# A change to a kernel

A Trainium2 kernel in raw Bass. Each change is traced through the code before it is run; then its result is given, and at the end why.

## The inputs

From the reference program:

~~~python
D_MODEL = 1024
BATCH = 1
SEQ = 512
DEPTH = 2
DEC_BATCH = 1
DEC_SEQ = 64
PAST_LEN = 256
CHUNK = 64
MLA_HEADS = 8
MLA_Q_RANK = 384
MLA_KV_RANK = 256
MLA_NOPE = 64
MLA_ROPE = 32
MLA_V = 64
MLA_SCALE = (MLA_NOPE + MLA_ROPE) ** -0.5
RET_HEADS = 4
RET_DK = 64
RET_DV = 128
BAND_HEADS = 8
BAND_HD = 64
BAND_PREV_CHUNKS = 8
BAND_WINDOW = BAND_PREV_CHUNKS * CHUNK
MAX_REL = 128
MEM_LEN = 256
MEM_HEADS = 4
MEM_HD = 128
D_FF = 4 * D_MODEL
N_BRANCH = 3
ROPE_THETA = 10000.0
EPS = 1e-6
Q_BLOCK = 128
NEG_INF = -1e30
IN_SIZES = (MLA_Q_RANK, MLA_KV_RANK, MLA_ROPE,
            RET_HEADS * RET_DK, RET_HEADS * RET_DK, RET_HEADS * RET_DV, RET_HEADS * RET_DV,
            BAND_HEADS * BAND_HD, BAND_HEADS * BAND_HD, BAND_HEADS * BAND_HD,
            N_BRANCH * D_MODEL)
IN_WIDTH = sum(IN_SIZES)
kernel_name = 'hybrid_mla_retention_band_stream_step'
~~~

The reference program's inputs, by name, type and shape:

~~~text
x_prompt: float32 [1, 512, 1024]
x_sample: float32 [1, 64, 1024]
cache_mla_ckv: float32 [2, 1, 256, 256]
cache_mla_kpe: float32 [2, 1, 256, 32]
state_ret: float32 [2, 1, 4, 64, 128]
cache_band_k: float32 [2, 1, 256, 8, 64]
cache_band_v: float32 [2, 1, 256, 8, 64]
cache_mem_k: float32 [2, 1, 256, 4, 128]
cache_mem_v: float32 [2, 1, 256, 4, 128]
mem_prompt: float32 [1, 256, 1024]
g_pre_mix: float32 [2, 1024]
w_in: float32 [2, 1024, 6816]
g_mla_q: float32 [2, 384]
w_mla_uq: float32 [2, 384, 8, 96]
g_mla_kv: float32 [2, 256]
w_mla_ukv: float32 [2, 256, 8, 128]
g_ret_gn: float32 [2, 512]
band_rel_bias: float32 [2, 8, 257]
w_br_a: float32 [2, 512, 1024]
w_br_b: float32 [2, 512, 1024]
w_br_c: float32 [2, 512, 1024]
b_gate: float32 [2, 3072]
w_out: float32 [2, 1024, 1024]
g_post_mix: float32 [2, 1024]
g_pre_mem: float32 [2, 1024]
g_mem: float32 [2, 1024]
w_mem_q: float32 [2, 1024, 4, 128]
w_mem_k: float32 [2, 1024, 4, 128]
w_mem_v: float32 [2, 1024, 4, 128]
w_mem_o: float32 [2, 4, 128, 1024]
g_post_mem: float32 [2, 1024]
g_pre_ff: float32 [2, 1024]
w_up: float32 [2, 1024, 4096]
w_down: float32 [2, 4096, 1024]
g_post_ff: float32 [2, 1024]
~~~

## The kernel

This version passes the check below. Parts that the changes do not touch are left out, as marked.

~~~python
from contextlib import ExitStack
import numpy as np
import concourse.bass as bass
from concourse import mybir
F32 = mybir.dt.float32
F32R = mybir.dt.float32r
ALU = mybir.AluOpType
ACT = mybir.ActivationFunctionType
AX_X = mybir.AxisListType.X
P = 128
DEPTH = 2
D = 1024
SEQ, DEC, PAST, MEM = 512, 64, 256, 256
NT = SEQ + DEC
HALF = NT // 2
KEYS = NT + PAST
KT = D // P
MLA_HEADS, NOPE, ROPE, MLA_V = 8, 64, 32, 64
QK = NOPE + ROPE
QR, CR = 384 // P, 256 // P
RET_HEADS, RET_DK, RET_DV = 4, 64, 128
BAND_HEADS, BAND_HD = 8, 64
MEM_HEADS, MEM_HD = 4, 128
FF = 4 * D
FF_CHUNKS = FF // D
OT = 512 // P
CHUNK = 64
EPS = 1e-6
NEG = -1e30
U_MLA_IN = QR + CR + 1
U_BRANCH = KT + KT // 2
U_RET = 2 * (2 + 2 * 2)
U_BAND = 4 * 3
U_MEM = MEM_HEADS * 3
U_FF = 2 * FF // P
_UNITS = U_MLA_IN + MLA_HEADS + 3 * U_BRANCH + U_RET + U_BAND + KT + U_MEM + KT // 2 + U_FF
UNITS = (_UNITS + 3) // 4 * 4
SPARE = UNITS - _UNITS
RING, RAW = 4, 2
LEAD = RING
GAINS = {}
# ... lines 42 to 47 left out
NGAIN = _c
CONST = {}
# ... lines 50 to 55 left out
NCONST = _c
Q_TILES = [(i * P, (0, (i + 1) * P), [(j * P, P, j) for j in range(i + 1)]) for i in range(SEQ // P)]
Q_TILES.append((NT - P, (SEQ, DEC + PAST), [(DEC, P, 4), (DEC + P, P, 5), (0, DEC, 6)]))
MEM_TILES = [(i * P, (0, MEM), [(0, P, 0), (P, P, 1)]) for i in range(SEQ // P)]
MEM_TILES.append((NT - P, (MEM, MEM), [(0, P, 2), (P, P, 3)]))
NQ = len(Q_TILES)
V_TOKENS = [(i * P, P, i) for i in range(SEQ // P)]
ITEMS = (MLA_HEADS + BAND_HEADS + MEM_HEADS) * NQ
I_BAND = MLA_HEADS * NQ
I_MEM = I_BAND + BAND_HEADS * NQ
def out_tokens(tiles, i):
    t0 = tiles[i][0]
    return (t0, t0 + P, 0) if i < NQ - 1 else (SEQ, NT, P - DEC)
def plan(groups, per_group, offsets):
    at = {-1: [(0, step) for step in range(len(offsets))]}
    for g in range(1, groups):
        for step, off in enumerate(offsets):
            assert off < per_group - 2
            at.setdefault((g - 1) * per_group + off, []).append((g, step))
    return at
PLAN_MLA = plan(MLA_HEADS, NQ, (-1, 0, 1, 2))
PLAN_BAND = plan(BAND_HEADS // 2, 2 * NQ, (1, 3, 5, 7))
PLAN_MEM = plan(MEM_HEADS, NQ, (-1, 0, 1, 2))
MEM_FIRST = 3
PLAN_MEM[-1] = PLAN_MEM[-1][MEM_FIRST:]
HALVES = [(0, HALF, 0), (512, HALF, HALF)]
JOBS = 250
GATES = 3 * KT + RET_HEADS
REQS = 12 + RET_HEADS
READY = 27
ROUNDS = 21
ROOTS = 9 + RET_HEADS
SQUARES = 7 * KT + QR + CR
STORES = 2 + 2 * 2 + 2 * (BAND_HEADS // 2) + 2 * MEM_HEADS
LAYER_LOADS = 5
RET_LOADS = 2
DVE_PHASES = 4
AHEAD = dict(sq=KT, ask=KT // 2, rounded=KT // 2, done=1)
def build(nc, x_in, mem_in, w_in, ckv_in, kpe_in, state_in, bandk_in, bandv_in, memk_in, memv_in,
          bias_in, gain_in, gain_x_in, const_in, rope_in, y_out, ckv_out, kpe_out, retp_out, rets_out,
          bandk_out, bandv_out, memk_out, memv_out):
    with ExitStack() as ctx:
        def sb(name, cols, dt=F32):
            return ctx.enter_context(nc.sbuf_tensor(name, [P, cols], dt))
        def bank(name, n):
            return ctx.enter_context(nc.psum_tensor(name, [P, 512 * n], F32))
        def sem(name):
            return ctx.enter_context(nc.semaphore(name))
        def tiles(ap, k):
            return ap.rearrange("p (k n) -> p k n", k=k)
        x_sb = sb("x", KT * NT)
        m_sb = sb("m", KT * NT)
        tmp_sb = sb("tmp", 2 * NT)
        rstd = sb("rstd", NT)
        q_sb = sb("q", 2 * NT)
        k_sb = sb("k", 2 * KEYS)
        v_sb = sb("v", 2 * 7 * P)
        probs_sb = sb("probs", 3 * 512)
        prob_sb, probT = probs_sb[:, 0:2 * 512], probs_sb[:, 2 * 512:3 * 512]
        bias_sb = sb("bias", 2 * 512)
        cs_sb = sb("cs", 2 * NT)
        const = sb("const", NCONST)
        gain = sb("gain", NGAIN)
        gain_x = sb("gain_x", KT)
        rstd_m = sb("rstd_m", MEM)
        rstd2 = sb("rstd2", NT)
        small = sb("small", 16)
        raw = sb("raw", RAW * D)
        w_hi = sb("w_hi", RING * D, F32R)
        w_lo = sb("w_lo", RING * D, F32R)
        arena = sb("arena", 3 * KT * NT + 2 * QR * NT + 2 * CR * KEYS, F32R)
        X, M = tiles(x_sb[:, :], KT), tiles(m_sb[:, :], KT)
        TMP, Q, K = tiles(tmp_sb[:, :], 2), tiles(q_sb[:, :], 2), tiles(k_sb[:, :], 2)
        V = v_sb[:, :].rearrange("p (s t n) -> p s t n", s=2, t=7)
        PROB, BIAS = tiles(prob_sb, 2), tiles(bias_sb[:, :], 2)
        COS, SIN = cs_sb[:, 0:NT], cs_sb[:, NT:2 * NT]
        SQ = Q
        RTMP = bias_sb[:, 0:NT]
        rstd_c = TMP[:, 1]
        MEM_RAW = tiles(bias_sb[:, :], 4)
        UPD = tiles(probs_sb[:, 0:2 * NT], 2)
        vT = tmp_sb[:, 0:KEYS]
        RAWS = tiles(raw[:, :], RAW)
        WHI, WLO = tiles(w_hi[:, :], RING), tiles(w_lo[:, :], RING)
        ZQ = tiles(m_sb[:, 0:QR * NT], QR)
        CKV = tiles(m_sb[:, QR * NT:QR * NT + CR * KEYS], CR)
        ST = tiles(k_sb[:, KEYS:KEYS + 6 * P], 6)
        KW = V[:, 1]
        QX = Q[:, 1]
        U0, O0, Z0 = 0, 2 * KT * NT, 3 * KT * NT
        def region(start, k, n):
            return tiles(arena[:, start:start + k * n], k)
        U_HL = region(U0, KT, NT), region(U0 + KT * NT, KT, NT)
        O_HL = region(O0, OT, NT), region(O0 + OT * NT, OT, NT)
        ZQ_HL = region(Z0 - 0, QR, NT), region(Z0 + QR * NT, QR, NT)
        CKV_HL = region(Z0 + 2 * QR * NT, CR, KEYS), region(Z0 + 2 * QR * NT + CR * KEYS, CR, KEYS)
        H_HL = region(O0, KT, NT), region(Z0, KT, NT)
        MEM_HL = region(Z0, KT, MEM), region(Z0 + KT * MEM, KT, MEM)
        job_ps = [bank(f"job{i}", 2) for i in range(2)]
        scores_ps = bank("scores", 2)
        score_ps = [scores_ps[:, i * 512:(i + 1) * 512] for i in range(2)]
        turn_ps = bank("turn", 1)
        out_ps = bank("outp", 1)
        def halves(ap):
            return ap.rearrange("p (b n) -> p b n", b=2)
        def job_halves(s, p0=0, p1=P):
            return halves(job_ps[s][p0:p1, :])[:, :, 0:HALF]
        def cst(name, i=0, w=1, p0=0, p1=P):
            return const[p0:p1, CONST[name] + i:CONST[name] + i + w]
        def g_col(name, i):
            if name == "next":
                return gain_x[:, i:i + 1]
            return gain[:, GAINS[name] + i:GAINS[name] + i + 1]
        IDENT = cst("ident", 0, P)
        ONES = cst("ones", 0, P)
# ... lines 171 to 178 left out
        score_done, negmax, exp_done, probs = sem("score_done"), sem("negmax"), sem("exp_done"), sem("probs")
# ... lines 180 to 189 left out
        def counts(*names):
            return {k: AHEAD.get(k, 0) for k in names}
        block = ctx.enter_context(nc.Block())
        @block.tensor
        def _(pe):
# ... lines 195 to 198 left out
            def add_squares(k, kt, pieces=HALVES):
                for po, nn, so in pieces:
                    mm = pe.matmul(scores_ps[:, po:po + nn], ONES, SQ[:, k % 2, so:so + nn],
                                   start=(k == 0), stop=(k == kt - 1))
                mm.then_inc(sq_used, 1)
            for k in range(KT):
                pe.wait_ge(sq_ready, k + 1)
                add_squares(k, KT)
            with pe.Fori(0, DEPTH) as l:
                n = counts("job", "unit", "sq", "ready", "item")
                at = dict(job=0, unit=0)
                def slot():
                    pe.wait_ge(job_free, l * JOBS + at["job"] + n["job"] + 1)
                    n["job"] += 1
                    return job_ps[(n["job"] - 1) % 2]
                def evicted(but=0):
                    pe.wait_ge(job_free, l * JOBS + at["job"] + n["job"] - but + 2)
                def settle():
                    pe.sem_inc(settled[0], 1)
                def wait_ready():
                    n["ready"] += 1
                    pe.wait_ge(ready, l * READY + n["ready"])
                def unit():
                    pe.wait_ge(lo_done, l * UNITS + at["unit"] + n["unit"] + 3)
                    s = n["unit"] % RING
                    n["unit"] += 1
                    return s
                def stat(k, kt, pieces=HALVES):
                    n["sq"] += 1
                    pe.wait_ge(sq_ready, l * SQUARES + n["sq"])
                    add_squares(k, kt, pieces)
                def project(s, kt, hl, at_col=0, step=P, m=P, pieces=HALVES, each_ready=False, stats=False):
                    ps = slot()
                    for k in range(kt):
# ... lines 233 to 237 left out
                        for w, x in ((WHI, hl[0]), (WHI, hl[1]), (WLO, hl[0])):
                            for po, nn, so in pieces:
                                mm = pe.matmul(ps[0:m, po:po + nn], w[:, s, c:c + m], x[:, k, so:so + nn],
                                               start=(k == 0 and w is WHI and x is hl[0]),
                                               stop=(k == kt - 1 and w is WLO))
                    mm.then_inc(job_done, 1)
                def plain(lhsT, rhs, m=P, pieces=HALVES):
                    ps = slot()
                    for po, nn, so in pieces:
                        mm = pe.matmul(ps[0:m, po:po + nn], lhsT, rhs[:, so:so + nn], start=True, stop=True)
                    mm.then_inc(job_done, 1)
                def turn_values(toks):
                    evicted()
                    ps = slot()
                    for c, w, t in toks:
                        o = (t // 4) * 512 + (t % 4) * P
                        mm = pe.transpose(ps[0:w, o:o + P], vT[:, c:c + w], IDENT)
                    mm.then_inc(job_done, 1)
                def scores(i, head):
                    t0, (c, w), _ = head["tiles"][i]
                    r0, r1 = head["rows"]
                    it = n["item"]
                    s = it % 2
                    pe.wait_ge(probs, l * ITEMS + it + 1)
                    chunked = head["mask"] and i < NQ - 1
                    mm = pe.matmul(score_ps[s][:, 0:w], Q[r0:r1, head["q"], t0:t0 + P], K[r0:r1, head["k"], c:c + w],
                                   start=True, stop=not chunked)
                    if chunked:
                        mm = pe.matmul(score_ps[s][:, w - P:w], cst("first", 0, P, 0, 1), cst("neg", 0, P, 0, 1),
                                       start=False, stop=True)
                    mm.then_inc(score_done, 1)
                    n["item"] += 1
                def turn(it, i, head):
                    pe.wait_ge(probs, l * ITEMS + it + 3)
                    pe.wait_ge(turned, l * ITEMS + it + 1)
                    for j, (c, w, _) in enumerate(head["tiles"][i][2]):
                        mm = pe.transpose(turn_ps[0:w, j * P:(j + 1) * P], PROB[:, it % 2, c:c + w], IDENT)
                    mm.then_inc(turn_done, 1)
                def weigh(it, i, head):
                    kts = head["tiles"][i][2]
                    pe.wait_ge(turned, l * ITEMS + it + 2)
                    pe.wait_ge(out_free, l * ITEMS + it + 1)
                    v0, v1, o0 = head["v"]
                    for j, (c, w, t) in enumerate(kts):
                        mm = pe.matmul(out_ps[o0:o0 + v1 - v0, 0:P], V[0:w, head["vs"], t, v0:v1],
                                       probT[0:w, j * P:(j + 1) * P], start=(j == 0), stop=(j == len(kts) - 1))
                    mm.then_inc(out_done, 1)
                def attend(heads, steps, when):
                    flat = [(h, i) for h in heads for i in range(NQ)]
                    base = n["item"]
                    groups = [steps(g) for g in range(1 + max(g for w in when.values() for g, _ in w))]
                    for g, step in when[-1]:
                        groups[g][step]()
                    evicted()
                    for h, i in flat[:2]:
                        scores(i, h)
                    for j in range(len(flat) + 1):
                        if j:
                            weigh(base + j - 1, flat[j - 1][1], flat[j - 1][0])
                        if j < len(flat):
                            turn(base + j, flat[j][1], flat[j][0])
                        if j + 2 < len(flat):
                            if flat[j + 2][1] == 0:
                                evicted()
                            scores(flat[j + 2][1], flat[j + 2][0])
                        for g, step in when.get(j, ()):
                            groups[g][step]()
                    pe.wait_ge(out_free, l * ITEMS + n["item"] + 1)
                def branch(after=None):
                    for e2 in range(KT // 2):
                        for e in range(2):
                            project(unit(), KT, U_HL)
                        s = unit()
                        for e in range(2):
                            project(s, OT, O_HL, at_col=e * OT * P)
                        if after:
                            after(e2)
# ... lines 315 to 318 left out
                project(unit(), KT, U_HL)
                evicted(but=1)
                plain(cst("rot_pe", 0, QK, 0, QK), TMP[0:QK, 0], m=QK)
                for i in range(1, QR):
# ... lines 323 to 325 left out
                    def keys_values():
                        if h == 0:
                            wait_ready()
                        s.append(unit())
                        project(s[0], CR, CKV_HL, at_col=QR * QK)
                        project(s[0], CR, CKV_HL, at_col=QR * QK, pieces=[(0, PAST, NT)])
                    def queries():
                        if h == 0:
                            for k in range(QR):
                                stat(k, QR)
                            wait_ready()
                        project(s[0], QR, ZQ_HL, step=QK, m=QK)
                    def rotate():
                        evicted()
                        plain(cst("rot_pe", 0, QK, 0, QK), Q[0:QK, h % 2], m=QK)
# ... lines 341 to 346 left out
                for p in range(RET_HEADS // 2):
# ... lines 348 to 354 left out
                    for c, w, t in V_TOKENS + [(SEQ, DEC, 4)]:
                        mm = pe.transpose(ps[0:w, t * P:(t + 1) * P], K[:, 0, c:c + w], IDENT)
                    mm.then_inc(job_done, 1)
                    for j in range(2):
                        r0, r1 = j * RET_DK, (j + 1) * RET_DK
# ... lines 360 to 362 left out
                        for c, w, t in V_TOKENS + [(SEQ, DEC, 4)]:
                            mm = pe.matmul(ps[0:w, t * P:t * P + w], K[r0:r1, 0, c:c + w], Q[r0:r1, 0, c:c + w],
                                           start=True, stop=True)
                        mm.then_inc(job_done, 1)
                        evicted()
                        ps = slot()
                        for c, w, t in V_TOKENS + [(SEQ, DEC, 4)]:
                            mm = pe.matmul(ps[r0:r1, t * P:(t + 1) * P], KW[0:w, t, r0:r1], V[0:w, 0, t, :],
                                           start=True, stop=True)
                        mm.then_inc(job_done, 1)
                        wait_ready()
                        ps = slot()
                        for c, w, t in V_TOKENS + [(SEQ, DEC, 4)]:
# ... lines 376 to 378 left out
                            if cross:
                                st = ST[r0:r1, t - 1 if t < 4 else 4, :]
                                mm = pe.matmul(ps[:, t * P:t * P + w], st, QX[r0:r1, c:c + w],
                                               start=False, stop=True)
                        mm.then_inc(job_done, 1)
                        evicted()
                        plain(ONES, TMP[:, 0])
# ... lines 386 to 390 left out
                def steps_band(p):
                    def values():
                        turn_values(V_TOKENS + [(SEQ, DEC, 6)])
                        pe.wait_ge(kv_loaded[p % 2], (l * 4 + p // 2 + 1) * 32)
                    return [lambda: project(unit(), KT, U_HL)] * 3 + [values]
# ... lines 396 to 399 left out
                def memory_stats(e2):
                    for k in (2 * e2, 2 * e2 + 1):
                        stat(k, KT, [(0, MEM, 0)])
# ... lines 403 to 408 left out
                def steps_mem(h):
                    def query():
                        project(unit(), KT, U_HL, each_ready=(h == 0), stats=(h == 0))
                        pe.wait_ge(kv_loaded[h % 2], (l * 4 + 2 + h // 2 + 1) * 32)
                    return [lambda: project(unit(), KT, MEM_HL, pieces=[(0, MEM, 0)])] * 2 + [
                        lambda: turn_values([(0, P, 0), (P, P, 1)]), query]
# ... lines 415 to 426 left out
                def chunk(first=False, last=False):
                    for e in range(KT):
                        project(unit(), KT, U_HL, each_ready=(first and e == 0), stats=(first and e == 0))
                    evicted()
                    for e in range(KT):
                        project(unit(), KT, H_HL)
                        if last and e:
                            stat(e - 1, KT)
# ... lines 435 to 452 left out
        def _(pool):
            pool.sem_inc(lo_done, 2)
            def lo(g, u):
                pool.wait_ge(hi_done, g + 1)
                nc.gpsimd.tensor_tensor(WLO[:, u % RING, :], RAWS[:, u % RAW, :], WHI[:, u % RING, :].bitcast(F32),
                                        ALU.subtract).then_inc(lo_done, 1)
            with pool.Fori(0, DEPTH * UNITS, RING) as g:
                for j in range(RING):
                    lo(g + j, j)
            for j in range(LEAD - 1):
                lo(DEPTH * UNITS + j, j)
        @block.scalar
        def _(act):
            def load(g, u):
                act.dma_start(RAWS[:, u % RAW, :], w_in[bass.ds(g, 1)].rearrange("a p n -> p (a n)"))\
                    .then_inc(raw_loaded[u % RAW], 16)
            def hi(g, turn, u):
                act.wait_ge(raw_loaded[u % RAW], (turn + u // RAW + 1) * 16)
                act.activation(WHI[:, u % RING, :], RAWS[:, u % RAW, :], ACT.Copy).then_inc(hi_done, 1)
            act.sem_inc(turned, 1)
            load(0, 0)
            load(1, 1)
            for u in range(LEAD - 1):
                hi(u, 0, u)
                act.wait_ge(lo_done, u + 3)
                if u < 2:
                    load(u + 2, u + 2)
            act.wait_ge(c_loaded, 16)
            def root_of_sum(dst, features, w=NT):
                if w == NT:
                    dst, src = halves(dst), halves(scores_ps[:, :])[:, :, 0:HALF]
                else:
                    src = scores_ps[:, 0:w]
                act.activation(dst, src, ACT.Sqrt, bias=cst("eps"), scale=1.0 / features).then_inc(act_done, 1)
            def round_hi(dst, src, name, i):
                return act.activation(dst, src, ACT.Copy, scale=g_col(name, i))
            for k in range(0, KT, 2):
                act.wait_ge(act_asked, k // 2 + 1)
# ... lines 491 to 498 left out
            with act.Fori(0, DEPTH) as l:
                n = counts("job", "unit", "gate", "sq", "ask", "item")
                at = dict(job=0, unit=0)
                def place():
                    u = n["unit"]
                    act.wait_ge(job_done, l * JOBS + at["job"] + n["job"] + 1)
                    hi(None, l * (UNITS // RAW) + at["unit_raw"], u + 3)
                    act.wait_ge(lo_done, l * UNITS + at["unit"] + u + 2 + 1 + 2)
                    load(l * UNITS + at["unit"] + (u + 4), u + 4)
                    n["unit"] += 1
                at["unit_raw"] = 0
                def asked():
                    n["ask"] += 1
                    act.wait_ge(act_asked, l * REQS + n["ask"])
                def evicted():
                    act.wait_ge(job_free, l * JOBS + at["job"] + n["job"] + 2)
                def square(k, src, w=NT):
                    act.wait_ge(sq_used, l * SQUARES + n["sq"] + 1)
                    n["sq"] += 1
                    act.activation(SQ[:, k % 2, 0:w], src, ACT.Square).then_inc(sq_ready, 1)
                def root_of(dst, features, w=NT):
                    act.wait_ge(sq_used, l * SQUARES + n["sq"] + 2)
                    root_of_sum(dst, features, w)
                def prepare_x(name):
                    for k in range(0, KT, 2):
                        asked()
                        for j in range(2):
                            ins = round_hi(U_HL[0][:, k + j], X[:, k + j], name, k + j)
                        ins.then_inc(rounded, 1)
                        for j in range(2):
                            square(k + j, X[:, k + j])
                def root(ap):
                    asked()
                    act.activation(ap, ap, ACT.Sqrt).then_inc(act_done, 1)
                def exps(i, head):
                    it = n["item"]
                    s = it % 2
                    w = head["tiles"][i][1][1]
                    act.wait_ge(negmax, l * ITEMS + it + 1)
                    src = PROB[:, s, 0:w] if head["bias"] else score_ps[s][:, 0:w]
                    act.activation(PROB[:, s, 0:w], src, ACT.Exp, bias=small[:, s * 4 + 1:s * 4 + 2],
                                   accum_out=small[:, s * 4 + 2:s * 4 + 3]).then_inc(exp_done, 1)
                    n["item"] += 1
                def copy_turned(it, i, head):
                    kts = head["tiles"][i][2]
                    act.wait_ge(turn_done, l * ITEMS + it + 1)
                    full = sum(k[1] == P for k in kts)
                    ins = act.activation(probT[:, 0:full * P], turn_ps[:, 0:full * P], ACT.Copy)
                    if full < len(kts):
                        w = kts[-1][1]
                        ins = act.activation(probT[0:w, full * P:(full + 1) * P],
                                             turn_ps[0:w, full * P:(full + 1) * P], ACT.Copy)
                    ins.then_inc(turned, 1)
                def round_output(it, i, head):
                    t0, t1, c0 = out_tokens(head["tiles"], i)
                    ot, o0, o1 = head["o"]
                    act.wait_ge(out_done, l * ITEMS + it + 2)
                    act.activation(O_HL[0][o0:o1, ot, t0:t1], out_ps[o0:o1, c0:P], ACT.Copy).then_inc(out_rounded, 1)
                def attend(heads, steps, when):
                    flat = [(h, i) for h in heads for i in range(NQ)]
                    base = n["item"]
                    for g, step in when[-1]:
                        steps(g)[step]()
                    exps(0, flat[0][0])
                    for j in range(len(flat) + 1):
                        if j:
                            round_output(base + j - 1, flat[j - 1][1], flat[j - 1][0])
                        if j + 1 < len(flat):
                            exps(flat[j + 1][1], flat[j + 1][0])
                        if j < len(flat):
                            copy_turned(base + j, flat[j][1], flat[j][0])
                        for g, step in when.get(j, ()):
                            steps(g)[step]()
                def branch(b, after=None):
                    for e in range(KT):
                        place()
                        n["job"] += 1
                        evicted()
                        act.activation(TMP[:, e % 2], TMP[:, e % 2], ACT.Sigmoid,
                                       bias=g_col("b_gate", b * KT + e)).then_inc(gate_done, 1)
                        n["gate"] += 1
                        if e % 2:
                            place()
                            n["job"] += 2
                            if after:
                                after(e // 2)
# ... lines 585 to 603 left out
                def count(jobs, places=0):
                    def step():
                        for _ in range(places):
                            place()
                        n["job"] += jobs
                    return step
                def steps_mla(h):
                    return [count(2, 1), count(1), count(1), count(1)]
# ... lines 612 to 630 left out
                def steps_band(p):
                    return [count(1, 1)] * 3 + [count(1)]
                heads = [dict(tiles=Q_TILES, bias=True, o=(h // 2, h % 2 * 64, h % 2 * 64 + 64)) for h in range(BAND_HEADS)]
                attend(heads, steps_band, PLAN_BAND)
                def round_merged(k):
                    for j in range(2):
                        ins = act.activation(U_HL[0][:, k + j], M[:, k + j], ACT.Copy)
                    ins.then_inc(rounded, 1)
                def memory(e2):
                    act.wait_ge(mem_loaded[e2 % 2], (l * (KT // 4) + e2 // 2 + 1) * 16)
                    for k in (2 * e2, 2 * e2 + 1):
                        square(k, MEM_RAW[:, k % 4], MEM)
                    for k in (2 * e2, 2 * e2 + 1):
                        ins = round_hi(MEM_HL[0][:, k], MEM_RAW[:, k % 4], "mem", k)
                    ins.then_inc(rounded, 1)
# ... lines 646 to 660 left out
                def steps_mem(h):
                    return [count(1, 1), count(1, 1), count(1), count(1, 1)]
# ... lines 663 to 680 left out
                def chunk(last=False):
                    for e in range(2 * KT):
                        place()
                        if last and e > KT:
                            evicted()
                            square(e - 1 - KT, M[:, e - 1 - KT])
                        n["job"] += 1
# ... lines 688 to 694 left out
                chunk(last=True)
                evicted()
                square(KT - 1, M[:, KT - 1])
                root_of(rstd[:, :], D)
# ... lines 699 to 704 left out
            for s in range(RAW):
                act.wait_ge(raw_loaded[s], (DEPTH * UNITS + LEAD) // RAW * 16)
        @block.vector
        def _(dve):
            v = nc.vector
            dve.sem_inc(job_free, 2)
            dve.sem_inc(probs, 2)
            dve.sem_inc(out_free, 1)
            dve.sem_inc(phase_done, 1)
            v.memset(small[:, :], 0.0)
            dve.drain()
            dve.wait_ge(x_loaded, 16)
            dve.wait_ge(c_loaded, 16)
            dve.wait_ge(gain_x_loaded, 16)
            dve.sem_inc(act_asked, KT // 2)
            for k in range(0, KT, 2):
                dve.wait_ge(rounded, k // 2 + 1)
# ... lines 722 to 728 left out
            with dve.Fori(0, DEPTH) as l:
                n = counts("job", "gate", "ready", "ask", "done", "item", "store", "rounded")
                at = dict(job=0)
                def job():
                    n["job"] += 1
                    dve.wait_ge(job_done, l * JOBS + at["job"] + n["job"] + 1)
                    return (n["job"] - 1) % 2
                def free(ins):
                    ins.then_inc(job_free, 1)
                def is_ready(ins):
                    n["ready"] += 1
                    ins.then_inc(ready, 1)
                def ask(ins):
                    n["ask"] += 1
                    ins.then_inc(act_asked, 1)
                def wait_act():
                    n["done"] += 1
                    dve.wait_ge(act_done, l * ROOTS + n["done"])
                def split(src, hi, lo):
                    v.tensor_copy(hi, src)
                    dve.drain()
                    return v.tensor_tensor(lo, src, hi.bitcast(F32), ALU.subtract)
                def copy_job(dst):
                    s = job()
                    free(v.tensor_copy(halves(dst), job_halves(s)))
                def scale_job(dst):
                    s = job()
                    free(v.tensor_tensor(halves(dst), job_halves(s), halves(rstd[:, :]), ALU.mult))
                def store(ins=None):
                    n["store"] += 1
                    dve.drain()
                    dve.sem_inc(store_asked, 1)
                def wait_stores():
                    dve.wait_ge(stored, (l * STORES + n["store"]) * 16)
                def lows(tiles_of, name, hl, k0, k1):
                    n["rounded"] += 1
                    dve.wait_ge(rounded, l * ROUNDS + n["rounded"])
                    for k in range(k0, k1):
                        if name:
                            ins = v.scalar_tensor_tensor(out=hl[1][:, k], in0=tiles_of(k), scalar=g_col(name, k),
                                                         in1=hl[0][:, k].bitcast(F32), op0=ALU.mult, op1=ALU.subtract)
                        else:
                            ins = v.tensor_tensor(hl[1][:, k], tiles_of(k), hl[0][:, k].bitcast(F32), ALU.subtract)
                    return ins
                def invert(ap):
                    wait_act()
                    v.reciprocal(ap, ap)
                    dve.drain()
                def update_x(name, following):
                    invert(rstd[:, :])
                    for k in range(0, KT, 2):
                        for j in range(2):
                            v.scalar_tensor_tensor(out=UPD[:, j], in0=M[:, k + j], scalar=g_col(name, k + j),
                                                   in1=rstd[:, :], op0=ALU.mult, op1=ALU.mult)
                        dve.drain()
                        ask(v.tensor_tensor(X[:, k:k + 2], X[:, k:k + 2], UPD, ALU.add))
                        if k:
                            is_ready(lows(lambda i: X[:, i], following, U_HL, k - 2, k))
# ... lines 787 to 789 left out
                def maxima(i, head):
                    it = n["item"]
                    s = it % 2
                    w = head["tiles"][i][1][1]
                    dve.wait_ge(score_done, l * ITEMS + it + 1)
                    src = score_ps[s][:, 0:w]
                    if head["bias"] is not None:
                        h = head["bias"]
                        if i == 0:
                            dve.wait_ge(b_loaded[h % 2], (l * 4 + h // 2 + 1) * 16)
                        parts = [(0, w, SEQ - w)] if i < NQ - 1 else [(0, DEC, SEQ - DEC), (DEC, w, SEQ - DEC - PAST)]
                        for a, b, x in parts:
                            v.scalar_tensor_tensor(out=PROB[:, s, a:b], in0=score_ps[s][:, a:b], scalar=BAND_HD ** -0.5,
                                                   in1=BIAS[:, h % 2, x:x + b - a], op0=ALU.mult, op1=ALU.add)
                        dve.drain()
                        src = PROB[:, s, 0:w]
                    v.tensor_reduce(small[:, s * 4 + 1:s * 4 + 2], src, AX_X, ALU.max, negate=True)\
                        .then_inc(negmax, 1)
                    n["item"] += 1
                def normalise(it, i, head):
                    s = it % 2
                    w = head["tiles"][i][1][1]
                    dve.wait_ge(exp_done, l * ITEMS + it + 1)
                    v.reciprocal(small[:, s * 4 + 3:s * 4 + 4], small[:, s * 4 + 2:s * 4 + 3])
                    dve.drain()
                    v.tensor_scalar(PROB[:, s, 0:w], PROB[:, s, 0:w], small[:, s * 4 + 3:s * 4 + 4], None,
                                    ALU.mult).then_inc(probs, 1)
                def split_output(it, i, head):
                    t0, t1, c0 = out_tokens(head["tiles"], i)
                    ot, o0, o1 = head["o"]
                    dve.wait_ge(out_rounded, l * ITEMS + it + 1)
                    v.tensor_tensor(O_HL[1][o0:o1, ot, t0:t1], out_ps[o0:o1, c0:P],
                                    O_HL[0][o0:o1, ot, t0:t1].bitcast(F32), ALU.subtract).then_inc(out_free, 1)
                def attend(heads, steps, when):
                    flat = [(h, i) for h in heads for i in range(NQ)]
                    base = n["item"]
                    for g, step in when[-1]:
                        steps(g)[step]()
                    maxima(0, flat[0][0])
                    for j in range(len(flat) + 1):
                        if j < len(flat):
                            normalise(base + j, flat[j][1], flat[j][0])
                        if j + 1 < len(flat):
                            maxima(flat[j + 1][1], flat[j + 1][0])
                        if j:
                            split_output(base + j - 1, flat[j - 1][1], flat[j - 1][0])
                            for g, step in when.get(j - 1, ()):
                                steps(g)[step]()
                def branch(first, after=None):
                    for e in range(KT):
                        if e % 2 == 0:
                            for j in range(2):
                                scale_job(TMP[:, j])
                        s = job()
                        n["gate"] += 1
                        dve.wait_ge(gate_done, l * GATES + n["gate"])
                        if first:
                            free(v.tensor_tensor(halves(M[:, e]), job_halves(s), halves(TMP[:, e % 2]), ALU.mult))
                        else:
                            v.tensor_tensor(halves(TMP[:, e % 2]), job_halves(s), halves(TMP[:, e % 2]), ALU.mult)
                            dve.drain()
                            free(v.tensor_tensor(M[:, e], M[:, e], TMP[:, e % 2], ALU.add))
                        if e % 2:
                            dve.drain()
                            if after:
                                after(e // 2)
# ... lines 856 to 883 left out
                    def queries():
                        if h == 0:
                            invert(rstd2[:, :])
                        s = job()
                        free(v.scalar_tensor_tensor(out=halves(Q[0:QK, b]), in0=job_halves(s, 0, QK), scalar=QK ** -0.5,
                                                    in1=halves(rstd2[0:QK, :]), op0=ALU.mult, op1=ALU.mult))
                    def keys_values():
                        s = job()
                        v.tensor_copy(halves(K[0:NOPE, b, 0:NT]), job_halves(s, 0, NOPE))
                        free(v.tensor_copy(halves(vT[:, 0:NT]), job_halves(s)))
                        s = job()
                        v.tensor_copy(K[0:NOPE, b, NT:KEYS], job_ps[s][0:NOPE, 0:PAST])
                        free(v.tensor_copy(vT[:, NT:KEYS], job_ps[s][:, 0:PAST]))
                    def rotate():
                        s = job()
                        v.tensor_tensor(halves(RTMP[NOPE:QK, :]), job_halves(s, NOPE, QK), halves(SIN[NOPE:QK, :]),
                                        ALU.mult)
                        v.tensor_tensor(Q[NOPE:QK, b], Q[NOPE:QK, b], COS[NOPE:QK, :], ALU.mult)
                        dve.drain()
                        free(v.tensor_tensor(Q[NOPE:QK, b], Q[NOPE:QK, b], RTMP[NOPE:QK, :], ALU.add))
                    def values():
                        s = job()
                        v.tensor_copy(V[:, b, 0:4, 0:MLA_V], tiles(job_ps[s][:, 0:512], 4)[:, :, NOPE:P])
                        v.tensor_copy(V[:, b, 4:6, 0:MLA_V], tiles(job_ps[s][:, 512:768], 2)[:, :, NOPE:P])
                        free(v.tensor_copy(V[0:DEC, b, 6, 0:MLA_V], job_ps[s][0:DEC, 768 + NOPE:768 + P]))
# ... lines 909 to 1007 left out
                def steps_band(p):
                    b = p % 2
                    def keys():
                        wait_stores()
                        scale_job(K[:, b, 0:NT])
                    def values():
                        s = job()
                        v.tensor_copy(V[:, b, 0:4, :], tiles(job_ps[s][:, 0:512], 4))
                        free(v.tensor_copy(V[0:DEC, b, 6, :], job_ps[s][0:DEC, 768:768 + P]))
                        store()
                        store()
                    return [lambda: scale_job(Q[:, b]), keys, lambda: scale_job(vT[:, 0:NT]), values]
# ... lines 1020 to 1025 left out
                def merged(k):
                    is_ready(lows(lambda i: M[:, i], None, U_HL, k, k + 2))
                def memory(e2):
                    lows(lambda i: MEM_RAW[:, i % 4], "mem", MEM_HL, 2 * e2, 2 * e2 + 2).then_inc(mem_split, 1)
# ... lines 1030 to 1037 left out
                    def keys():
                        wait_stores()
                        s = job()
                        free(v.tensor_tensor(K[:, b, 0:MEM], job_ps[s][:, 0:MEM], rstd_m[:, :], ALU.mult))
                    def values_t():
                        s = job()
                        free(v.tensor_tensor(vT[:, 0:MEM], job_ps[s][:, 0:MEM], rstd_m[:, :], ALU.mult))
                    def values():
                        s = job()
                        free(v.tensor_copy(V[:, b, 0:2, :], tiles(job_ps[s][:, 0:256], 2)))
                        store()
                        store()
                    def queries():
                        s = job()
                        free(v.scalar_tensor_tensor(out=halves(Q[:, b]), in0=job_halves(s), scalar=MEM_HD ** -0.5,
                                                    in1=halves(rstd[:, :]), op0=ALU.mult, op1=ALU.mult))
# ... lines 1054 to 1096 left out
        def _(sp):
# ... lines 1098 to 1100 left out
            def row(t, l, *more):
                ap = t[bass.ds(l, 1)]
                return ap
            with sp.Fori(0, DEPTH) as l:
                n = dict(store=0)
                def store(dst, src):
                    n["store"] += 1
                    sp.wait_ge(store_asked, l * STORES + n["store"])
                    sp.dma_start(dst, src).then_inc(stored, 16)
                sp.wait_ge(phase_done, l * DVE_PHASES + 1)
                sp.dma_start(gain[:, :], gain_in[bass.ds(l, 1)].rearrange("a p n -> p (a n)")).then_inc(layer_loaded, 16)
# ... lines 1112 to 1129 left out
                def load_bias(h):
                    sp.dma_start(BIAS[:, h % 2], bias_in[bass.ds(l, 1), h].rearrange("a p n -> p (a n)"))\
                        .then_inc(b_loaded[h % 2], 16)
                def load_band(p):
                    sp.dma_start(K[:, p % 2, NT:KEYS], bandk_in[bass.ds(l, 1), p].rearrange("a p n -> p (a n)"))\
                        .then_inc(kv_loaded[p % 2], 16)
                    sp.dma_start(V[:, p % 2, 4:6, :], bandv_in[bass.ds(l, 1), p].rearrange("a p t n -> p (a t) n"))\
                        .then_inc(kv_loaded[p % 2], 16)
# ... lines 1138 to 1140 left out
                for p in range(BAND_HEADS // 2):
                    store(bandk_out[bass.ds(l, 1), p].rearrange("a p n -> p (a n)"), K[:, p % 2, 0:NT])
                    store(bandv_out[bass.ds(l, 1), p].rearrange("a p n -> p (a n)"), vT[:, 0:NT])
                    for h in (2 * p, 2 * p + 1):
                        if h + 2 < BAND_HEADS:
                            sp.wait_ge(out_free, l * ITEMS + I_BAND + (h + 1) * NQ + 1)
                            load_bias(h + 2)
                    if p + 2 < BAND_HEADS // 2:
                        load_band(p + 2)
                def load_mem(h):
                    sp.dma_start(K[:, h % 2, MEM:2 * MEM], memk_in[bass.ds(l, 1), h].rearrange("a p n -> p (a n)"))\
                        .then_inc(kv_loaded[h % 2], 16)
                    sp.dma_start(V[:, h % 2, 2:4, :], memv_in[bass.ds(l, 1), h].rearrange("a p t n -> p (a t) n"))\
                        .then_inc(kv_loaded[h % 2], 16)
# ... lines 1155 to 1161 left out
                for h in range(MEM_HEADS):
                    store(memk_out[bass.ds(l, 1), h].rearrange("a p n -> p (a n)"), K[:, h % 2, 0:MEM])
                    store(memv_out[bass.ds(l, 1), h].rearrange("a p n -> p (a n)"), vT[:, 0:MEM])
                    if h + 2 < MEM_HEADS:
                        sp.wait_ge(out_free, l * ITEMS + I_MEM + (h + 1) * NQ + 1)
                        load_mem(h + 2)
            sp.wait_ge(phase_done, DEPTH * DVE_PHASES + 1)
            sp.dma_start(y_out, x_sb[:, :]).then_inc(stored, 16)
            sp.wait_ge(stored, (DEPTH * STORES + 1) * 16)
def counted(**n):
    want = dict(job=JOBS, unit=UNITS, gate=GATES, ready=READY, ask=REQS, item=ITEMS, done=ROOTS,
                store=STORES, sq=SQUARES, rounded=ROUNDS)
    assert all(want[k] + AHEAD.get(k, 0) == v for k, v in n.items()), n
def constants():
    c = np.zeros((P, NCONST), np.float32)
    def put(name, a):
        c[:a.shape[0], CONST[name]:CONST[name] + a.shape[1]] = a
# ... lines 1179 to 1222 left out
def kernel(**inputs):
# ... lines 1224 to 1226 left out
    def fm(x):
        return x.T.reshape(-1, P, x.shape[0]).transpose(1, 0, 2)
    def w_tile(w, width=P):
        return w.reshape(-1, P, w.shape[1]).transpose(1, 0, 2).reshape(P, -1)
    units = []
    def add(*parts):
        u = np.concatenate(parts, 1)
        units.append(np.pad(u, ((0, 0), (0, D - u.shape[1]))))
# ... lines 1235 to 1240 left out
        def branch(b, wb):
            for e in range(0, KT, 2):
                add(cols(zg + b * D + e * P))
                add(cols(zg + b * D + (e + 1) * P))
                add(w_tile(wb[:, e * P:(e + 1) * P]), w_tile(wb[:, (e + 1) * P:(e + 2) * P]))
# ... lines 1246 to 1282 left out
    def col(x):
        return x.reshape(DEPTH, -1, P).transpose(0, 2, 1)
# ... lines 1285 to 1290 left out
    bias = a["band_rel_bias"][:, :, np.clip(rel, -128, 128) + 128].astype(np.float32)
    bias[:, :, :CHUNK, SEQ - CHUNK:] = NEG
    def keyT(x, g):
        return x.reshape(DEPTH, x.shape[2], g, P).transpose(0, 2, 3, 1)
    def val(x, g):
        return x.reshape(DEPTH, 2, P, g, P).transpose(0, 3, 2, 1, 4)
# ... lines 1297 to 1304 left out
        bias=bias, gain=gains, gain_x=gain_x, const=consts, rope=rope)
# ... lines 1306 to 1311 left out
    args = [nc.dram_tensor("in_" + k, v.shape, F32, kind="ExternalInput").ap() for k, v in arrays.items()]
    args += [nc.dram_tensor("out_" + k, s, F32, kind="ExternalOutput").ap() for k, s in outs.items()]
# ... lines 1314 to 1330 left out
~~~

## The check

Each version is built for the chip and then run in the instruction-level simulator with its race detector on. The run must end, and the outputs must be finite and agree with the reference within bounds. A version can fail by a data race, a semaphore race, a deadlock, NaN or inf, wrong values, a read of memory that it has not written, or a refusal by the build. The simulator fills memory that was never written with NaN and refuses most reads of bytes that still belong to an earlier tile. The race detector takes semaphore waits and drains, with what follows from them, as order. Queue order serves between TensorE's matmuls and transposes, except in the row-tile case below; on another engine it does not order a compute instruction's write after an earlier compute instruction's read, whatever the distance. It also counts as data races, when nothing orders them, two engines on one PSUM bank and 32-partition quadrant, reads included; two matmuls from different row tiles of one tiling mode into one bank and quadrant; and two Pool instructions in which different Q7 cores both read or both write the same 16 partitions, the cores being counted from each operand's start partition. A wait on an engine's compute instruction covers its earlier compute instructions. Most reads of SBUF or PSUM bytes last written under another tensor's name are refused, padding included.

## Change 1, to the kernel above

~~~diff
--- before.py
+++ after.py
@@ -110,8 +110,8 @@
         q_sb = sb("q", 2 * NT)
         k_sb = sb("k", 2 * KEYS)
         v_sb = sb("v", 2 * 7 * P)
-        probs_sb = sb("probs", 3 * 512)
-        prob_sb, probT = probs_sb[:, 0:2 * 512], probs_sb[:, 2 * 512:3 * 512]
+        prob_sb = sb("prob", 3 * 512)
+        probT = sb("probT", 512)
         bias_sb = sb("bias", 2 * 512)
         cs_sb = sb("cs", 2 * NT)
         const = sb("const", NCONST)
@@ -127,13 +127,13 @@
         X, M = tiles(x_sb[:, :], KT), tiles(m_sb[:, :], KT)
         TMP, Q, K = tiles(tmp_sb[:, :], 2), tiles(q_sb[:, :], 2), tiles(k_sb[:, :], 2)
         V = v_sb[:, :].rearrange("p (s t n) -> p s t n", s=2, t=7)
-        PROB, BIAS = tiles(prob_sb, 2), tiles(bias_sb[:, :], 2)
+        PROB, BIAS = tiles(prob_sb[:, :], 3), tiles(bias_sb[:, :], 2)
         COS, SIN = cs_sb[:, 0:NT], cs_sb[:, NT:2 * NT]
         SQ = Q
         RTMP = bias_sb[:, 0:NT]
         rstd_c = TMP[:, 1]
         MEM_RAW = tiles(bias_sb[:, :], 4)
-        UPD = tiles(probs_sb[:, 0:2 * NT], 2)
+        UPD = tiles(prob_sb[:, 0:2 * NT], 2)
         vT = tmp_sb[:, 0:KEYS]
         RAWS = tiles(raw[:, :], RAW)
         WHI, WLO = tiles(w_hi[:, :], RING), tiles(w_lo[:, :], RING)
@@ -258,7 +258,7 @@
                     r0, r1 = head["rows"]
                     it = n["item"]
                     s = it % 2
-                    pe.wait_ge(probs, l * ITEMS + it + 1)
+                    pe.wait_ge(exp_done, l * ITEMS + it + 1)
                     chunked = head["mask"] and i < NQ - 1
                     mm = pe.matmul(score_ps[s][:, 0:w], Q[r0:r1, head["q"], t0:t0 + P], K[r0:r1, head["k"], c:c + w],
                                    start=True, stop=not chunked)
@@ -268,10 +268,10 @@
                     mm.then_inc(score_done, 1)
                     n["item"] += 1
                 def turn(it, i, head):
-                    pe.wait_ge(probs, l * ITEMS + it + 3)
+                    pe.wait_ge(probs, l * ITEMS + it + 1)
                     pe.wait_ge(turned, l * ITEMS + it + 1)
                     for j, (c, w, _) in enumerate(head["tiles"][i][2]):
-                        mm = pe.transpose(turn_ps[0:w, j * P:(j + 1) * P], PROB[:, it % 2, c:c + w], IDENT)
+                        mm = pe.transpose(turn_ps[0:w, j * P:(j + 1) * P], PROB[:, it % 3, c:c + w], IDENT)
                     mm.then_inc(turn_done, 1)
                 def weigh(it, i, head):
                     kts = head["tiles"][i][2]
@@ -292,14 +292,14 @@
                     for h, i in flat[:2]:
                         scores(i, h)
                     for j in range(len(flat) + 1):
+                        if j + 2 < len(flat):
+                            if flat[j + 2][1] == 0:
+                                evicted()
+                            scores(flat[j + 2][1], flat[j + 2][0])
                         if j:
                             weigh(base + j - 1, flat[j - 1][1], flat[j - 1][0])
                         if j < len(flat):
                             turn(base + j, flat[j][1], flat[j][0])
-                        if j + 2 < len(flat):
-                            if flat[j + 2][1] == 0:
-                                evicted()
-                            scores(flat[j + 2][1], flat[j + 2][0])
                         for g, step in when.get(j, ()):
                             groups[g][step]()
                     pe.wait_ge(out_free, l * ITEMS + n["item"] + 1)
@@ -470,6 +470,7 @@
                 act.wait_ge(raw_loaded[u % RAW], (turn + u // RAW + 1) * 16)
                 act.activation(WHI[:, u % RING, :], RAWS[:, u % RAW, :], ACT.Copy).then_inc(hi_done, 1)
             act.sem_inc(turned, 1)
+            act.sem_inc(exp_done, 2)
             load(0, 0)
             load(1, 1)
             for u in range(LEAD - 1):
@@ -535,8 +536,8 @@
                     s = it % 2
                     w = head["tiles"][i][1][1]
                     act.wait_ge(negmax, l * ITEMS + it + 1)
-                    src = PROB[:, s, 0:w] if head["bias"] else score_ps[s][:, 0:w]
-                    act.activation(PROB[:, s, 0:w], src, ACT.Exp, bias=small[:, s * 4 + 1:s * 4 + 2],
+                    src = PROB[:, it % 3, 0:w] if head["bias"] else score_ps[s][:, 0:w]
+                    act.activation(PROB[:, it % 3, 0:w], src, ACT.Exp, bias=small[:, s * 4 + 1:s * 4 + 2],
                                    accum_out=small[:, s * 4 + 2:s * 4 + 3]).then_inc(exp_done, 1)
                     n["item"] += 1
                 def copy_turned(it, i, head):
@@ -561,10 +562,10 @@
                         steps(g)[step]()
                     exps(0, flat[0][0])
                     for j in range(len(flat) + 1):
+                        if j + 1 < len(flat):
+                            exps(flat[j + 1][1], flat[j + 1][0])
                         if j:
                             round_output(base + j - 1, flat[j - 1][1], flat[j - 1][0])
-                        if j + 1 < len(flat):
-                            exps(flat[j + 1][1], flat[j + 1][0])
                         if j < len(flat):
                             copy_turned(base + j, flat[j][1], flat[j][0])
                         for g, step in when.get(j, ()):
@@ -708,7 +709,6 @@
         def _(dve):
             v = nc.vector
             dve.sem_inc(job_free, 2)
-            dve.sem_inc(probs, 2)
             dve.sem_inc(out_free, 1)
             dve.sem_inc(phase_done, 1)
             v.memset(small[:, :], 0.0)
@@ -799,20 +799,20 @@
                             dve.wait_ge(b_loaded[h % 2], (l * 4 + h // 2 + 1) * 16)
                         parts = [(0, w, SEQ - w)] if i < NQ - 1 else [(0, DEC, SEQ - DEC), (DEC, w, SEQ - DEC - PAST)]
                         for a, b, x in parts:
-                            v.scalar_tensor_tensor(out=PROB[:, s, a:b], in0=score_ps[s][:, a:b], scalar=BAND_HD ** -0.5,
+                            v.scalar_tensor_tensor(out=PROB[:, it % 3, a:b], in0=score_ps[s][:, a:b], scalar=BAND_HD ** -0.5,
                                                    in1=BIAS[:, h % 2, x:x + b - a], op0=ALU.mult, op1=ALU.add)
                         dve.drain()
-                        src = PROB[:, s, 0:w]
+                        src = PROB[:, it % 3, 0:w]
                     v.tensor_reduce(small[:, s * 4 + 1:s * 4 + 2], src, AX_X, ALU.max, negate=True)\
                         .then_inc(negmax, 1)
                     n["item"] += 1
                 def normalise(it, i, head):
                     s = it % 2
                     w = head["tiles"][i][1][1]
-                    dve.wait_ge(exp_done, l * ITEMS + it + 1)
+                    dve.wait_ge(exp_done, l * ITEMS + it + 3)
                     v.reciprocal(small[:, s * 4 + 3:s * 4 + 4], small[:, s * 4 + 2:s * 4 + 3])
                     dve.drain()
-                    v.tensor_scalar(PROB[:, s, 0:w], PROB[:, s, 0:w], small[:, s * 4 + 3:s * 4 + 4], None,
+                    v.tensor_scalar(PROB[:, it % 3, 0:w], PROB[:, it % 3, 0:w], small[:, s * 4 + 3:s * 4 + 4], None,
                                     ALU.mult).then_inc(probs, 1)
                 def split_output(it, i, head):
                     t0, t1, c0 = out_tokens(head["tiles"], i)
@@ -825,16 +825,18 @@
                     base = n["item"]
                     for g, step in when[-1]:
                         steps(g)[step]()
-                    maxima(0, flat[0][0])
+                    for h, i in flat[:2]:
+                        maxima(i, h)
                     for j in range(len(flat) + 1):
                         if j < len(flat):
                             normalise(base + j, flat[j][1], flat[j][0])
-                        if j + 1 < len(flat):
-                            maxima(flat[j + 1][1], flat[j + 1][0])
+                        if j:
+                            for g, step in when.get(j - 1, ()):
+                                steps(g)[step]()
+                        if j + 2 < len(flat):
+                            maxima(flat[j + 2][1], flat[j + 2][0])
                         if j:
                             split_output(base + j - 1, flat[j - 1][1], flat[j - 1][0])
-                            for g, step in when.get(j - 1, ()):
-                                steps(g)[step]()
                 def branch(first, after=None):
                     for e in range(KT):
                         if e % 2 == 0:
~~~

### Trace

1. The hunks in order.
 - Allocation: `prob_sb` becomes three 512-column slots, and `probT` gets its own 512-column tensor. That is 2048 bytes per partition more.
 - Views: `PROB` has three slots. `UPD` is columns 0 to 1151 of `prob_sb`.
 - PE `scores`: the wait moves from `probs` to `exp_done`. PE `turn`: threshold `it + 1`, slot `it % 3`.
 - PE `attend`: `scores(j+2)` goes ahead of `weigh(j-1)` and `turn(j)`.
 - ACT: initial `sem_inc(exp_done, 2)`; `exps` uses slot `it % 3`; `exps(j+1)` goes ahead of `round_output(j-1)`.
 - DVE: the initial `sem_inc(probs, 2)` is removed. `maxima` and `normalise` use `it % 3`, and `normalise` waits on `exp_done` at `it + 3`.
 - DVE `attend`: two maxima up front, then normalise(j), steps(j-1), maxima(j+2), split_output(j-1).

2. Space. The tensors with known widths sum after the change to 205,920 bytes: x and m 36,864; tmp 4,608; rstd 2,304; q 4,608; k 6,656; v 7,168; prob and probT 8,192; bias 4,096; cs 4,608; gain_x 32; rstd_m 1,024; rstd2 2,304; small 64; raw 8,192; w_hi and w_lo 32,768; arena 82,432. The Trainium skill's SBUF page gives about 208 KiB usable. That leaves about 6,900 bytes for `const` and `gain`, whose widths are in left-out lines. The total cannot be formed, so a small risk of refusal stays.

3. Semaphore values. `exp_done` starts at 2, so `scores(it)` waiting for `it + 1` means exp(it-2) is done: item 0 needs 1, item 2 needs 3, item 99 needs 100. `normalise(0)` needs 3, which is exp(0). `probs` now starts at 0 and `turn(0)` needs 1, which is normalise(0). ITEMS = (8+8+4)*5 = 100, and layer 1 adds 100 to each threshold. The initial increment and the exp increments both come from ACT, so no second engine can meet the wait.

4. Can PE overwrite a score bank still being read? `score_ps[it % 2]` is read by maxima(it), and for unbiased heads by exp(it). exp(it) waits on `negmax`, so exp(it) being done covers both readers before `scores(it+2)` writes. Neighbouring items use different banks.

5. Can slot `it % 3` be overwritten while the transpose reads it? maxima(j+2) writes slot (j+2)%3 = (j-1)%3, read by turn(j-1). maxima(j+2) waits on `score_done` of item j+2, and PE issues `scores(j+2)` at the top of trip j, behind turn(j-1) of trip j-1. The wait covers earlier PE instructions. Item 3 in slot 0 waits for scores(3), behind turn(0). The unbiased exp(j+2) inherits the order through `negmax`. Layer 1 restarts at slot 0 after item 99 (slot 0), and PE has by then waited for every `out_free`.

6. `small` keeps two sets of columns. maxima(j+2) writes column s*4+1 after normalise(j), which waited for exp(j), the last reader of that column. exp(j+2) writes column s*4+2 after `negmax` of j+2, behind reciprocal(j) and its drain. Column s*4+3 is rewritten by reciprocal(j+2) with the drain of normalise(j+1) in between. No overlap remains.

7. The core pipeline without steps. PE trip j: scores(j+2) needs exp(j) (ACT trip j-1), weigh(j-1) needs split(j-2) (DVE trip j-1), turn(j) needs normalise(j). DVE trip j: maxima(j+2) needs scores(j+2), and split(j-1) needs ACT trip j's round_output(j-1), behind exps(j+1) whose maxima ran in DVE trip j-1. This makes no cycle. A head change is also served: for MLA, scores(5) in PE trip 3 calls `evicted()`, which needs the job of key 2, and DVE trip 3 runs that step before maxima(5).

8. The steps now precede `split_output(j-1)` on DVE. Does any step wait for something that needs that split? Printed waits in steps that reach another queue are `wait_stores()` in the band and memory `keys`. SP waits on `out_free` between its stores, so each must be walked.

9. Band: `plan(4, 10, (1,3,5,7))` puts the keys of groups 1, 2, 3 at 3, 13, 23, run in DVE trips 4, 14, 24. Trip 14 waits for group 1's stores, which SP issues after `out_free` shows items 0 to 9 split. The last of these is in DVE trip 10. Trip 24 needs 20 items, reached in trip 20. Trip 4 needs group 0's stores, ahead of any such wait. For bias, maxima(10) in trip 8 needs `load_bias(2)`, released by split(4) in trip 5; maxima(35) in trip 33 needs split(29) in trip 30. Band closes with trips to spare.

10. Memory: `plan(4, 5, (-1,0,1,2))`. Group 1 has keys at -1, values_t at 0, values at 1, query at 2. Group 2's first step lands at (2-1)*5-1 = 4. `PLAN_MEM[-1]` is cut to (0,3) and (1,0), leaving these positions unchanged. The return list of the DVE `steps_mem` is left out, but the PE list (key project, value project, `turn_values`, query) fixes the job order its functions must follow.
 - DVE trip 2 runs group 1's `values`, whose two `store()` calls raise `n["store"]` by 2.
 - DVE trip 5 runs `normalise(5)`, then key 4: `keys` of group 2, which begins `wait_stores()`: `dve.wait_ge(stored, (l * STORES + n["store"]) * 16)`. That count includes both stores of head 1.

11. SP at that time, h = 0: the two stores of head 0, then `sp.wait_ge(out_free, l * ITEMS + I_MEM + (h + 1) * NQ + 1)`, that is I_MEM + 6 in layer 0. `out_free` starts at 1 and rises once per split, so this needs local items 0 to 4 split. Only afterwards does SP reach `store(memk_out ..., K[:, 1, ...])` for h = 1. By the end of DVE trip 4 the splits are 0 to 3, giving I_MEM + 5. split_output(4) is in trip 5, now after the steps and maxima(7).

12. So DVE waits for head 1's stores, SP waits for split(4) before issuing them, and split(4) stands behind DVE's wait. Could another path raise either semaphore? In the printed code `out_free` rises only in `split_output` after the initial 1, and these `stored` increments come only from SP, which takes its waits in order. The removed order, split_output(4) before key 4 in the same trip, supplied exactly this increment.

13. Does it happen on every schedule? The waits are on fixed counts in fixed queue order, so timing does not matter. It occurs in layer 0, in the memory attention.

14. Earlier failures. `UPD` fits, as 1152 columns are within 1536, and `probT` is written by copy_turned before weigh reads it. copy_turned(j) waits for `turn_done` of j, behind weigh(j-1), so `probT` is free. MLA slot reuse holds: keys of head 2 at key 4 run after scores(4) of PE trip 2, and its V write at key 7 follows weigh(4). No race shows in the MLA or band phases.

15. Weighing: the deadlock of steps 10 to 12 is certain from the printed lines. The space total is only open. The forecast is a hang, with DVE in `wait_stores()` of memory group 2 and SP on `out_free` at I_MEM + 6.

Verdict before the run: it deadlocks (chance of passing: 4 in 100).

### Result

The version deadlocked.

~~~text
DeadlockException: Deadlock detected!
simulate(): machine quiescent with 18 timeline(s) still parked — deadlock:
  Core 0: DVE waits for SP, SP waits for DVE.
  The program has branches, so an instruction said to be still to come may never run.
  Core 0: DVE is stuck at I-15962 (RegisterAlu, just before kernel.py:1043): stored (Sem135) is 256 and must be >= 288. SP I-16690 (DMACopy, kernel.py:1111) adds 16 on each pass of its loop, and SP is stuck in that loop at I-16894; 22 more instructions would add to it.
  Core 0: SP is stuck at I-16894 (DMACopy, kernel.py:1153): out_free (Sem121) is 85 and must be >= 86. DVE I-13849 (Tenso
~~~

## Trying a fix

Steps 10 to 12 found it: DVE wants `stored` 288 and has 256, head 1's two stores missing; SP wants `out_free` 86 and has 85, `split_output(4)` missing. SP must issue those stores before that wait; splitting before the steps would deadlock MLA's `scores(5)` at `evicted()`.

~~~diff
--- before.py
+++ after.py
@@ -1165,7 +1165,7 @@
                     store(memk_out[bass.ds(l, 1), h].rearrange("a p n -> p (a n)"), K[:, h % 2, 0:MEM])
                     store(memv_out[bass.ds(l, 1), h].rearrange("a p n -> p (a n)"), vT[:, 0:MEM])
-                    if h + 2 < MEM_HEADS:
-                        sp.wait_ge(out_free, l * ITEMS + I_MEM + (h + 1) * NQ + 1)
-                        load_mem(h + 2)
+                    if 0 < h < MEM_HEADS - 1:
+                        sp.wait_ge(out_free, l * ITEMS + I_MEM + h * NQ + 1)
+                        load_mem(h + 1)
             sp.wait_ge(phase_done, DEPTH * DVE_PHASES + 1)
             sp.dma_start(y_out, x_sb[:, :]).then_inc(stored, 16)
~~~

Head 1's stores now precede the wait for split(4), so DVE trip 5 gets 288. Trip 10 needs head 2's stores, which wait only for split(4). Loads 2 and 3 still follow splits 4 and 9 and come before the PE queries of trips 7 and 12. Store order and counts stay the same, and no space is added. Left-out lines or a race later in the run could still hide a fault, but the risk looks small. Chance of passing: 87 in 100.

The patched version passed the check.

The pass confirms that issuing head 1's stores before the split(4) wait ends the cycle, with no race found; the patched version was not run on a chip. It cures the fault and gives up no part of the change. "Wait only for split(4)" is false: head 2's stores also wait for `store_asked`, which DVE raises in trip 7. "SP must issue those stores before that wait" is too strict. Another, untested place is on DVE: run `split_output(4)` before the key-4 steps in trip 5, and also `split_output(9)` before the key-9 steps in trip 10, because the unpatched SP waits for split(9) before it issues head 2's stores.

## Why change 1 failed

The deciding rule comes from the code: each queue takes its waits in program order, so a wait holds back every later instruction of its queue. The kernel before the change had the same waits, but there split(4) preceded the key-4 steps in trip 5. A chip would hang too (not run): the Trainium skill's page on debugging hangs names an unsatisfiable set of semaphore waits as a cause.

The trace in hindsight. The forecast of a hang was right, with the right cause, and steps 10 to 12 decided it. One sentence is too narrow: step 8 names `wait_stores()` as the steps' printed wait that reaches another queue, but `job()` also waits on PE's `job_done`. This does no harm, since PE issues the jobs of key j-1 in its trip j-1, behind weigh(j-2), which needs no split later than split(j-3). The failing run settles step 2's open space total, since the program was built and simulated. It also got through the MLA and band attention of layer 0 without a reported race, as step 14 expected. It never reached layer 1; the slot restart in step 5 is shown by the pass of the patched version. Step 10 inferred the DVE order of `steps_mem` from the PE list, and step 14 rested on the left-out DVE `steps_mla`.

To carry over. When an engine's loop is reordered so that prefetch steps run before the instruction that releases a resource, follow each step's wait through the third queue, here SP's `out_free` wait between stores, and compare the trip of that wait with the trip of the release for every plan, since the band offsets left slack and the memory offset of -1 left none.
